# A change to a kernel

A Trainium2 kernel in raw Bass. Each change is traced through the code before it is run; then its result is given, and at the end why.

## The inputs

From the reference program:

~~~python
D_MODEL = 1024
BATCH = 1
SEQ = 256
DEPTH = 2
CHUNK = 64
Q_BLOCK = 128
N_A_LAYERS = DEPTH // 2
N_B_LAYERS = DEPTH - N_A_LAYERS
DIFF_HEADS = 8
DIFF_HEAD_DIM = D_MODEL // (2 * DIFF_HEADS)
DIFF_V_DIM = 2 * DIFF_HEAD_DIM
SB_HEADS = 16
SB_HEAD_DIM = D_MODEL // SB_HEADS
PEER_HEADS = 8
PEER_N_KEYS = 128
PEER_N_EXPERTS = PEER_N_KEYS * PEER_N_KEYS
PEER_TOPK = 16
PEER_QUERY_DIM = 128
PEER_HALF = PEER_QUERY_DIM // 2
PEER_TOKEN_BLOCK = 128
ROPE_THETA = 10000.0
LN_EPS = 1e-5
RMS_EPS = 1e-5
DEEPNORM_ALPHA = (2.0 * DEPTH) ** 0.25
DEEPNORM_BETA = (8.0 * DEPTH) ** -0.25
DEPTH_2 = 4
N_MIXERS = 3
D_FF = 4 * D_MODEL
RMS_EPS_2 = 1e-6
N_BUCKETS = 32
MAX_DISTANCE = 128
N_BIAS_HEADS = 16
A_HEADS = 16
A_HEAD_DIM = 64
IDX_HEADS = 8
IDX_DIM = 64
TOPK_MAX = 256
A_IN = A_HEADS * A_HEAD_DIM + 2 * A_HEAD_DIM + IDX_HEADS * IDX_DIM + IDX_DIM + IDX_HEADS
B_HEADS = 16
B_KV_HEADS = 4
B_HEAD_DIM = 64
WINDOW = 128
B_IN = (B_HEADS + 2 * B_KV_HEADS) * B_HEAD_DIM
def setup_inputs(seed=0):
    out = dict(first_inputs(seed))
    for name, value in second_inputs(seed + 1).items():
        if name != "x":
            out[name + "_2"] = value
    return out
def setup_inputs(seed=0):
    import zlib
    import numpy as np
    out = dict(_drawn_inputs(seed))
    spreads = {}
    factors = {'a_q_gain_2': 8.0,
     'a_k_gain_2': 8.0,
     'b_q_gain_2': 8.0,
     'b_k_gain_2': 8.0,
     'c_q_a_gain_2': 8.0,
     'c_kv_a_gain_2': 8.0,
     'c_q_gain_2': 8.0,
     'c_k_gain_2': 8.0}
    for name, (base, spread) in spreads.items():
        noise = np.random.default_rng([zlib.crc32(name.encode()), seed]).standard_normal(out[name].shape)
        drawn = base * np.exp(spread * noise) if base else spread * noise
        out[name] = __import__('jax').numpy.asarray(drawn.astype(out[name].dtype))
    for name, factor in factors.items():
        out[name] = (out[name] * factor).astype(out[name].dtype)
    return out
~~~

## The kernel

This version passes the check below. Parts that the changes do not touch are left out, as marked.

~~~python
import itertools
import math
from contextlib import ExitStack
import numpy as np
import concourse.bass as bass
from concourse import mybir
F32 = mybir.dt.float32
F32R = mybir.dt.float32r
U32 = mybir.dt.uint32
I32 = mybir.dt.int32
ALU = mybir.AluOpType
ACT = mybir.ActivationFunctionType
AX = mybir.AxisListType
P = 128
T = 256
NT = T // P
D = 1024
KB = D // P
BANK = 512
SLOTS = 4
SLOT_COLS = 512
FF = 4 * D
FB = FF // P
HD = 64
HEADS = 16
DIFF_V = 128
PEER_HEADS, PEER_KEYS, TOPK, SEL = 8, 128, 16, 128
IDX_HEADS, K_SEL = 8, 64
KV_HEADS = 4
Q_RANK, KV_RANK, NOPE, ROPE, QK = 256, 128, 64, 32, 96
# ... lines 31 to 63 left out
ROUTE_AT = (1, 3, 4, 6)
ROPE_COLS = 2304
# ... lines 66 to 71 stand in the diff
STICK_TURN, PIECE_COLS = 8, 256
STICK_PIECES = (10, 11, 13, 14, 16, 17, 19, 20, 22, 23, 25, 26)
# ... lines 74 to 102 left out
def constants():
    c = np.zeros((P, CONST_WIDTH), np.float32)
    def put(name, value):
        at, width = CONST_COLS[name]
# ... lines 107 to 120 left out
    ang = np.arange(T, dtype=np.float32)[:, None] * inv[None, :]
# ... lines 122 to 140 left out
        before = self.total
# ... lines 142 to 145 left out
        self.bank, self.filled, self.freed, self.free = bank, filled, freed, freed - 1
class Chunk:
    def columns(self, k, at, w):
        return self.view[:, k, at:at + w]
class HalvedChunk(Chunk):
    def columns(self, k, at, w):
        if w == SLOT_COLS:
            return self.halves[:, :, k, :]
        return self.halves[:, at // PIECE_COLS, k, at % PIECE_COLS:at % PIECE_COLS + w]
def build(nc, A, out):
    es = ExitStack()
    with es:
# ... lines 158 to 211 left out
        sums = sb("sums", [P, 64])
# ... lines 213 to 219 left out
        ang = sb("ang", [P, NT, 4, ROPE])
        keysT = heads_arena[:, KB * T + D:KB * T + 2 * D].rearrange("p (h k) -> p h k", h=PEER_HEADS)
        scores = y[:, :, 0:2048]
        peer_qT = heads_arena[:, 0:D].rearrange("p (b t) -> p b t", t=P)
# ... lines 224 to 253 left out
        psum = [es.enter_context(nc.psum_tensor(f"psum{b}", [P, BANK], F32)) for b in range(8)]
        rel_bias = sb("rel_bias", [P, HEADS])
        neg_sink = sb("neg_sink", [P, HEADS])
# ... lines 257 to 263 left out
        def small_at(name):
            at, width = SMALL_COLS[name]
            return small[:, at:at + width]
# ... lines 267 to 275 left out
        psum_filled = [sem(f"psum_filled{b}") for b in range(8)]
        psum_freed = [sem(f"psum_freed{b}") for b in range(8)]
# ... lines 278 to 287 left out
        bias_read = sem("bias_read")
# ... lines 289 to 324 left out
        angle_ready = sem("angle_ready")
        sine_ready = sem("sine_ready")
# ... lines 327 to 347 left out
        def group(bank, times=1, fill=True):
            g = Group(bank, fills[bank] + 1, frees[bank] + 1)
            fills[bank] += times if fill else 0
            frees[bank] += times
            return g
# ... lines 353 to 445 left out
        class Piece:
# ... lines 447 to 454 left out
            def columns(self, k, at=0, w=PIECE_COLS):
                return self.view[:, k, at:at + w]
        class KeptPiece:
# ... lines 458 to 461 left out
            def columns(self, k, at=0, w=PIECE_COLS):
                return self.view[:, k, at:at + w]
        class PlacedPiece:
# ... lines 465 to 468 left out
            def columns(self, k, at=0, w=PIECE_COLS):
                return self.views[k // 4][:, k % 4, at:at + w]
# ... lines 471 to 474 left out
        def maps_turned(t, banks):
            parts = [([maps[t][:, b + j, 0, :] for j in range(4)], xT[:, b:b + 4, t * P:(t + 1) * P]) for b in (0, 4)]
            return Turn(parts, banks)
        def diff_turned(t, banks):
            qs = [([y[:, t, (b + j) * P:(b + j + 1) * P] for j in range(4)], diff_q[t][:, b:b + 4, :]) for b in (0, 4)]
            return Turn(qs + turn_tile(y[:, :, D:2 * D], diff_k, t), banks)
        class Second:
            def __init__(self):
                self.t, self.norm, self.keys = 1, (0, 1), 16
                self.block = diff_block(1, 0, 2)
                self.turn = diff_turned(1, (3, 4, 5, 6))
                n = HEADS // 2
                self.probs0, self.done0 = probs_ready.plan(HEADS), unit_done.plan(n)
                self.s, self.turned = [], []
                for j in range(n):
                    self.s.append([group(2 + m) for m in range(2)])
                    self.turned.append(group(4 + j % 2))
                self.values = [group(6 + j % 2, fill=False) for j in range(n // 2)]
                self.o_turn = maps_turned(1, (4, 5))
                self.out = self.o_turn.done
                half_release[:] = [(psum_filled[self.block[-1].bank], self.block[-1].filled)] * 2
                self.o = [Piece(src, n, 2 + n % 2) for n, src in enumerate(column_pieces(A["w_o_a"][0], 0)[0:2])]
# ... lines 497 to 499 left out
                self.peer_q = [Piece(src, n, 2 + n % 2) for n, src in enumerate(column_pieces(A["peer_w_q"][0], 0)[0:2])]
                self.peer_q += [KeptPiece(peer_chunks[1], n, 2 + n) for n in range(2)]
                self.scores = [group(4 + b) for b in range(4)]
        class Stick:
            def __init__(self, t):
                self.t, self.norm, self.keys, banks = t, (2, t), 32, (2 * t, 2 * t + 1)
# ... lines 506 to 510 left out
                queries = column_pieces(A["w_q_b"][0], 0)
# ... lines 512 to 526 left out
            def heads(self, b):
# ... lines 528 to 585 left out
        diff_out_blocks = [(c, 0, n * SLOT_COLS, SLOT_COLS, 0, group(1 + n)) for n, c in enumerate(diff_out_chunks)]
        later_blocks[3] = diff_block(1, 3, 3)
        peer_turn = Turn(turn_tile(x, xT, 0), (4, 5))
# ... lines 589 to 600 stand in the diff
        for run in LN_RUNS:
            ln_root[run] = root_asked.plan()
            if run == (0, 0):
                diff_root.append(root_asked.plan())
# ... lines 605 to 608 left out
        kept_o = in_weights(A["w_o_b"][0], 0, 3, second.peer_q[3].group)
        mixed.append(plan_mixed(1))
        ln_in[EARLY_RUNS[0]] = plan_rows()
        stick = [Stick(0)]
        mixed.append(plan_mixed(2))
        ln_in[EARLY_RUNS[1]] = plan_rows()
        stick.append(Stick(1))
        mixed.append(plan_mixed(3))
        ln_in[EARLY_RUNS[2]] = plan_rows()
# ... lines 618 to 624 stand in the diff
        for slot, buffers in ((1, (6, 7)), (2, (0, 1))):
            picks = [n for n in range(WINDOWS * SEL) if n % GATHER_SLOTS in buffers]
# ... lines 627 to 633 left out
        for run, groups in ln_in.items():
# ... lines 635 to 771 left out
        def _(sp):
# ... lines 773 to 775 left out
            def load_chunks(chunks):
                for c in chunks:
                    if c.after:
                        sp.wait_ge(*c.after)
                    sp.dma_start(c.to, c.src).then_inc(c.sem, 16)
            def load_weights(p, first=0, last=None):
                load_chunks(p.chunks[first:last])
            def load_seam_chunk(c):
                sp.wait_ge(*c.after)
                for ks, loaded in ((slice(0, KB // 2), seam_half_loaded), (slice(KB // 2, KB), c.sem)):
                    sp.dma_start(c.to[:, ks, :], c.src[:, ks, :]).then_inc(loaded, 16)
# ... lines 787 to 797 left out
            def load_ln_rows():
                turned = gain_turn.last
                sp.wait_ge(psum_filled[turned.bank], turned.filled)
# ... lines 801 to 812 left out
            def load_keys(layer):
                sp.dma_start(keysT, A["peer_sub_keys"][layer]).then_inc(keys_loaded, 16)
# ... lines 815 to 832 left out
            for src, rows in ((A["norm_mix"], 4 * KB), (A["norm_mlp"], 4 * KB), (A["c_q_a_gain"], 2), (A["c_kv_a_gain"], 1)):
                sp.dma_start(norm_gains[gain_at:gain_at + rows, :],
                             src.rearrange("n (k p) -> (n k) p", p=P)).then_inc(bias_read, 16)
                gain_at += rows
            sp.dma_start(pos_i[:, :], A["positions"][0].rearrange("(t p) -> p t", p=P),
                         allow_slow_non_contiguous=True).then_inc(bias_read, 16)
            sp.dma_start(rel_bias[0:N_BUCKETS, :], A["rel_bias"]).then_inc(bias_read, 16)
# ... lines 840 to 843 left out
            load_chunks(diff_out_chunks[1:2])
            load_chunks(peer_chunks)
# ... lines 846 to 852 stand in the diff
            load_stick(second.o[0:2])
            load_stick(second.peer_q[0:2])
            scored = second.scores[3]
            sp.wait_ge(psum_filled[scored.bank], scored.filled)
            load_keys(1)
            for s in stick:
                load_stick(s.pieces[0:2])
                if s.t == 0:
                    load_chunks([kept_o])
                    for n in range(2):
                        used = second.o[2 + n].group
                        sp.wait_ge(psum_filled[used.bank], used.filled)
# ... lines 865 to 886 left out
            for t in range(NT):
                for half, g in enumerate(layers[-1].mlp.down[t]):
                    columns = slice(half * BANK, (half + 1) * BANK)
                    sp.wait_ge(psum_freed[g.bank], g.freed)
                    sp.dma_start(out[0, t * P:(t + 1) * P, columns], x[:, t, columns]).then_inc(stored, 16)
            sp.wait_ge(stored, 16 * 2 * NT)
        @block.tensor
        def _(pe):
            def bank_free(g):
                if g.free > 0:
                    pe.wait_ge(psum_freed[g.bank], g.free)
            def copied(g):
                pe.wait_ge(psum_freed[g.bank], g.freed)
            def turns(turn, first=0, last=None):
                for srcs, dst, g in turn.groups[first:last]:
# ... lines 902 to 906 left out
                    mm.then_inc(psum_filled[g.bank], 1)
            def project(blocks, block0=0, turned=None, source=xT, in_parts=False, second_half=None):
                slot_chunk = None
                for n, (c, c0, _, w, t, g) in enumerate(blocks):
# ... lines 911 to 918 left out
                    for k in range(c.rows):
# ... lines 920 to 923 left out
                        if n == 0 and turned and k % 4 == 0:
                            copied(turned[k // 4])
                        if in_parts and k % (KB // FIRST_PARTS) == 0:
                            pe.wait_ge(first_loaded[k * FIRST_PARTS // KB], 32)
# ... lines 928 to 940 stand in the diff
                turns(turn)
            def turn_prepared(turn, n):
# ... lines 943 to 945 left out
            def map_scores(g, t, h, nk):
                rows = slice(HD * (h % 2), HD * (h % 2) + HD)
                pe.matmul(psum[g.bank][:, 0:nk], diff_q[t][rows, h // 2, :], diff_k[rows, h // 2, 0:nk], start=True, stop=True)\
                    .then_inc(psum_filled[g.bank], 1)
            def attend(att, kind, first=0, last=NT * HEADS, turn=None):
                q, k, v = heads_of(kind)
                for i in range(first, last + 4):
                    if i < last:
                        h, t, nk = unit(i)
                        g = att.s[i]
                        if kind == "latent":
# ... lines 957 to 960 left out
                            pe.matmul(psum[g.bank][:, 0:nk], q(h, t), k(h, nk), start=True, stop=True)\
                                .then_inc(psum_filled[g.bank], 1)
# ... lines 963 to 965 left out
                        elif i % 2 == 0:
                            bank_free(g)
                            pe.matmul(psum[g.bank][:, 0:2 * nk], qT[:, h // 2, t * P:(t + 1) * P], paired_keys(kind, h, nk),
                                      start=True, stop=True).then_inc(psum_filled[g.bank], 1)
# ... lines 970 to 973 left out
                    if first <= i - 2 < last:
# ... lines 975 to 981 left out
                        mm.then_inc(psum_filled[g.bank], 1)
# ... lines 983 to 998 left out
            def turned_piece(c, t):
                to = piece_loaded_to(c)
# ... lines 1001 to 1004 left out
                mm.then_inc(psum_filled[c.group.bank], 1)
            def piece(c, t):
                to = piece_loaded_to(c)
                for k in range(KB):
                    mm = pe.matmul(to[:, 0:PIECE_COLS], xT[:, k, t * P:(t + 1) * P], c.columns(k), start=(k == 0), stop=(k == KB - 1))
                mm.then_inc(psum_filled[c.group.bank], 1)
            def stick_scores(s, b):
# ... lines 1012 to 1021 left out
                mm.then_inc(psum_filled[g.bank], 1)
            def stick_later(s, b):
# ... lines 1024 to 1033 left out
                mm.then_inc(psum_filled[g.bank], 1)
            def stick_values(s, b):
                heads, e = s.heads(b), stick_e[s.t][b % 2]
# ... lines 1037 to 1040 left out
                for n, h in enumerate(heads):
                    to = psum[g.bank][HD * (h % 2):HD * (h % 2) + HD, h // 2 % 4 * P:(h // 2 % 4 + 1) * P]
# ... lines 1043 to 1046 left out
            def stick_step(s, pair):
# ... lines 1048 to 1061 left out
                for j, first in enumerate(STICK_AT[t]):
                    both = (2 * j, 2 * j + 1)
# ... lines 1064 to 1075 left out
            def late_step(s, pair):
# ... lines 1077 to 1085 left out
                if QUERY_PIECES <= pair < QUERY_PIECES + 4:
                    if pair == QUERY_PIECES:
                        copied(s.peer_turn.last)
                    turned_piece(s.peer_q[pair - QUERY_PIECES], t)
                if pair == QUERY_SCORES:
                    pe.wait_ge(keys_loaded, s.keys)
                    for c in s.peer_q:
                        copied(c.group)
# ... lines 1094 to 1106 stand in the diff
                    turns(s.turn)
                for j, first in enumerate(SECOND_AT):
                    turned = s.turned[j]
                    if pair == first:
# ... lines 1111 to 1113 left out
                        for m, g in enumerate(s.s[j]):
                            bank_free(g)
                            map_scores(g, t, 2 * j + m, T)
                    if pair == first + 2:
# ... lines 1118 to 1123 left out
                        mm.then_inc(psum_filled[turned.bank], 1)
# ... lines 1125 to 1137 left out
                    turns(s.o_turn)
            def first_queries():
# ... lines 1140 to 1158 stand in the diff
            def rows_everywhere(run, n):
                g, row0 = ln_in[run][n], n // 2 * ROW_BLOCKS + run[0] * KB + n % 2 * 4
                pe.wait_ge(ln_rows_loaded, 32)
                bank_free(g)
# ... lines 1163 to 1165 left out
                mm.then_inc(psum_filled[g.bank], 1)
# ... lines 1167 to 1178 left out
            def early_input(l, pair):
                if pair == EARLY_TURN:
                    turn_normed(l.x_turn[0], l.normed0)
                if EARLY_CHUNK <= pair < EARLY_CHUNK + KB // 2:
                    c, c0, _, w, t, g = l.in0[0][0]
                    if pair == EARLY_CHUNK:
                        pe.wait_ge(weight_loaded[c.slot], c.loaded)
                        bank_free(g)
# ... lines 1187 to 1191 left out
                    if pair == EARLY_CHUNK + KB // 2 - 1:
                        mm.then_inc(psum_filled[g.bank], 1)
            def experts():
# ... lines 1195 to 1200 stand in the diff
                        else:
                            stick_step(stick[w - 1], pair)
                        if w < WINDOWS - 1:
                            late_step(late[w], pair)
                        if w > 0 and EARLY_ROWS <= pair < EARLY_ROWS + 4:
                            rows_everywhere(EARLY_RUNS[w - 1], pair - EARLY_ROWS)
                        if w < WINDOWS - 1 and LATE_ROWS <= pair < LATE_ROWS + 4:
                            rows_everywhere(late[w].norm, pair - LATE_ROWS)
# ... lines 1209 to 1215 left out
            def index_scores(index):
                t = index.t
                for h, g in enumerate(index.s):
                    half = slice(HD * (h % 2), HD * (h % 2) + HD)
                    bank_free(g)
                    pe.matmul(psum[g.bank][:, 0:(t + 1) * P], qT[half, KB + h // 2, t * P:(t + 1) * P],
                              kT[half, 1, 0:(t + 1) * P], start=True, stop=True).then_inc(psum_filled[g.bank], 1)
# ... lines 1223 to 1350 left out
            def attended_out(l, t):
                groups = l.att.v[t * HEADS // l.att.per:(t + 1) * HEADS // l.att.per]
# ... lines 1353 to 1388 left out
            pe.wait_ge(bias_read, 16 * 6)
            turns(gain_turn)
            bank_free(bias_row_group)
            pe.matmul(psum[bias_row_group.bank][0:HEADS, 0:384], rel_bias[0:N_BUCKETS, :],
                      const_at("bucket_of")[0:N_BUCKETS, :], start=True, stop=True)\
                .then_inc(psum_filled[bias_row_group.bank], 1)
# ... lines 1395 to 1412 left out
        def _(act):
            def filled(g):
                act.wait_ge(psum_filled[g.bank], g.filled)
            def turns(turn, scales=None, first=0, last=None):
                for n, (srcs, dst, g) in enumerate(turn.groups[first:last]):
# ... lines 1418 to 1420 left out
                    act.activation(dst, src, ACT.Copy, scale=scales[n] if scales else 1.0).then_inc(psum_freed[g.bank], 1)
            def outputs(blocks, to):
                for _, _, at, w, t, g in blocks:
                    filled(g)
                    act.activation(to(t, at, w), psum[g.bank][:, 0:w], ACT.Copy).then_inc(psum_freed[g.bank], 1)
# ... lines 1426 to 1430 left out
            def exps(att, sink0=None, first=0, last=NT * HEADS):
                for u in range(first, last):
                    h, t, nk = unit(u)
                    act.wait_ge(psum_freed[att.s[u].bank], att.s[u].freed)
                    if u >= 3:
                        act.wait_ge(psum_filled[att.t[u - 3].bank], att.t[u - 3].filled)
# ... lines 1437 to 1444 left out
            def then(ins):
                steps[0] += 1
                ins.then_inc(act_step, 1)
                return steps[0]
# ... lines 1449 to 1470 left out
            def stick_outputs(s, half):
                act.wait_ge(unit_done.sem, s.done0 + (half + 1) * s.n // 2)
                g = s.out[half]
                act.activation(stick_oT[s.t][:, 4 * half:4 * half + 4, :], psum[g.bank][:, :].rearrange("p (b t) -> p b t", t=P),
                               ACT.Copy).then_inc(psum_freed[g.bank], 1)
            def stick_piece(s, n, kind):
# ... lines 1477 to 1480 left out
                if kind == 0:
                    last = act.activation(stick_kT[:, 2 * n:2 * n + 2, t * P:(t + 1) * P], pairs, ACT.Copy)
                elif kind == 1:
                    for r in range(2):
                        rows = slice(HD * r, HD * r + HD)
                        last = act.activation(stick_q[t][rows, 2 * n:2 * n + 2, r, :], pairs[rows, :, :], ACT.Copy, scale=HD ** -0.5)
# ... lines 1487 to 1496 stand in the diff
                t = s.t
# ... lines 1498 to 1501 left out
                for j, first in enumerate(STICK_AT[t]):
                    both = (2 * j, 2 * j + 1)
                    if pair == first + 1:
                        exps_done[0] = stick_exps_of_scores(s, both)
# ... lines 1506 to 1511 left out
            def late_step(s, pair):
# ... lines 1513 to 1516 left out
                if QUERY_PIECES < pair <= QUERY_PIECES + 4:
# ... lines 1518 to 1520 left out
                    act.activation(peer_qT[:, 2 * n:2 * n + 2, :], psum[g.bank][:, 0:PIECE_COLS].rearrange("p (b t) -> p b t", t=P),
                                   ACT.Copy).then_inc(psum_freed[g.bank], 1)
# ... lines 1523 to 1540 left out
            def gate(w, h):
                e = slice(h * TOPK, (h + 1) * TOPK)
                act.wait_ge(gate_asked.sem, w * PEER_HEADS + h + 1)
# ... lines 1544 to 1558 left out
            def last_pick(n):
                k = n % SEL
                act.wait_ge(dotted.sem, n + 1)
                act.activation(gelu[:, k:k + 1], dots[:, k:k + 1], ACT.Gelu).then_inc(gelu_given.sem, 1)
# ... lines 1563 to 1586 stand in the diff
                    squares(0, y[:, 0, D:2 * D])
                if pair == EARLY_ROOT_IN + 1:
# ... lines 1589 to 1591 left out
            def experts():
                for w in range(WINDOWS):
                    for pair in range(PAIRS_IN_TILE):
# ... lines 1595 to 1598 left out
                        if w == WINDOWS - 1 and pair >= EARLY_SQUARES:
                            early_input(layers[0], pair)
# ... lines 1601 to 1609 stand in the diff
                            gate(w, h + 2)
# ... lines 1611 to 1614 left out
            def squares(t, to):
                act.activation(to, x[:, t, :], ACT.Square, accum_out=sums[:, t:t + 1])\
# ... lines 1617 to 1625 left out
            def high_part(m, q, i=0):
# ... lines 1627 to 1632 left out
                act.activation(split_piece[n][0][:, :], raw_piece[n], ACT.Copy).then_inc(high_ready.sem, 1)
            def split_input(l, t):
                for j, (_, dst, g) in enumerate(l.mlp_turn[t].groups):
                    act.wait_ge(psum_freed[g.bank], g.freed)
                    act.activation(split_x[0][:, 4 * j:4 * j + 4, t * P:(t + 1) * P], dst, ACT.Copy).then_inc(x_high.sem, 1)
            def mlp(l):
                m = l.mlp
                def hidden_high_part(n, i=0):
# ... lines 1641 to 1643 left out
                    for b, g in enumerate(m.up[n]):
                        act.activation(hidden[:, n % 2, b * T:(b + 1) * T], psum[g.bank][:, T:2 * T], ACT.Copy).then_inc(hidden_copied.sem, 1)
# ... lines 1646 to 1664 left out
            def keys_apart(part, t, at, pairs):
# ... lines 1666 to 1668 left out
                heads = psum[g.bank][:, 0:P * pairs].rearrange("p (b t) -> p b t", t=P)
                to = kT[:, at:at + 2 * pairs, here].rearrange("p (b r) t -> p b r t", r=2)
# ... lines 1671 to 1736 left out
            def latent(l):
# ... lines 1738 to 1746 left out
                def keys(t, first=0, last=None):
                    for _, _, at, w, _, g in l.kv_blocks[t][first:last]:
# ... lines 1749 to 1753 left out
                        act.activation(k96[:, t, h * QK:(h + n) * QK].rearrange("p (h d) -> p h d", d=QK)[:, :, 0:NOPE],
                                       src[:, :, 0:NOPE], ACT.Copy).then_inc(psum_freed[g.bank], 1)
# ... lines 1756 to 1815 left out
        def _(dve):
            steps = [0]
            def then(ins):
                steps[0] += 1
                ins.then_inc(dve_step, 1)
                dve.wait_ge(dve_step, steps[0])
# ... lines 1822 to 1827 left out
            def filled(g):
                dve.wait_ge(psum_filled[g.bank], g.filled)
            def copied(g):
                dve.wait_ge(psum_freed[g.bank], g.freed)
# ... lines 1832 to 1861 left out
            def attend(att, kind, mask0=None, sink0=None, first=0, last=NT * HEADS, between=None):
                scale = QK ** -0.5 if kind == "latent" else HD ** -0.5
                for i in range(first, last + 5):
# ... lines 1865 to 1893 left out
                    if u >= first and (u + 1) % att.per == 0:
# ... lines 1895 to 1903 left out
                        to = y if kind == "diff" else o
# ... lines 1905 to 1914 left out
            def layer_norm(k, t):
# ... lines 1916 to 1929 left out
                for n, op in enumerate((ALU.mult, ALU.mult, ALU.add, ALU.add)):
                    g, part = ln_in[k, t][n], x[:, t, n % 2 * BANK:(n % 2 + 1) * BANK]
                    if n == 2:
                        yield
# ... lines 1934 to 1937 left out
                        copied(ln_in[k, t][2])
                    dve.tensor_tensor(part, part, psum[g.bank][:, :], op).then_inc(psum_freed[g.bank], 1)
# ... lines 1940 to 1946 stand in the diff
                    found = [mark(dve.max(v[:, n:n + 8], row)) for row, v, _ in chains]
                    for (row, v, i), m in zip(chains, found):
# ... lines 1949 to 1985 left out
                dve.wait_ge(routed.sem, w * PEER_HEADS + h + 1)
            def shares(w, h):
                e = slice(h * TOPK, (h + 1) * TOPK)
                dve.wait_ge(gate_given.sem, w * PEER_HEADS + h + 1)
# ... lines 1990 to 2032 left out
            def stick_step(s, pair):
                t = s.t
                for j, first in enumerate(STICK_AT[t]):
                    both = (2 * j, 2 * j + 1)
# ... lines 2037 to 2058 left out
            def norm_given(l, n, root, to):
                roots(l.root[root], 1)
                dve.tensor_scalar(to, x[:, n % NT, :], rstd[:, 0:1], None, ALU.mult).then_inc(normed.sem, 1)
# ... lines 2062 to 2097 left out
            def second_step(s, pair):
                for at, n, half in SECOND_ROPES:
                    if pair == at:
                        block, heads = later_blocks[1] if n == 1 else s.block, SLOT_COLS // HD // 2
                        last = (at, n, half) == SECOND_ROPES[-1]
                        rope(block, half * heads, (half + 1) * heads, in_ready.sem if last else None)
                        if last:
                            dve.wait_ge(in_ready.sem, diff_in0 + 3)
                for j, first in enumerate(SECOND_AT):
                    turned, probsT = s.turned[j], second_probsT[j % 2]
# ... lines 2108 to 2116 left out
                    if pair == first + 4:
# ... lines 2118 to 2120 left out
                        dve.tensor_copy(probsT, psum[turned.bank][:, :].rearrange("p (b t) -> p b t", t=P)).then_inc(psum_freed[turned.bank], 1)
# ... lines 2122 to 2129 left out
            def experts():
# ... lines 2131 to 2135 left out
                rope(later_blocks[2])
                dve.wait_ge(x_loaded, 16)
# ... lines 2138 to 2147 stand in the diff
                shares(0, 1)
                dve.wait_ge(bias_written, 16)
                second_norm = sublayer_norm(second.t)
                for w in range(WINDOWS):
                    for pair in range(PAIRS_IN_TILE):
# ... lines 2153 to 2167 left out
                        if w == 0:
                            second_step(second, pair)
                            if pair in SECOND_NORM_STEPS:
                                next(second_norm, None)
                        elif w <= NT:
                            stick_step(stick[w - 1], pair)
                        if w <= NT:
                            late_step(late[w], pair)
                            if pair == STICK_NORM_STEPS[0]:
                                norm = layer_norm(*late[w].norm)
                            if pair in STICK_NORM_STEPS:
# ... lines 2179 to 2188 stand in the diff
                        elif w < WINDOWS - 1:
                            if pair == ROUTE_NEXT[0]:
                                steps = routes(w + 1)
                            if pair in ROUTE_NEXT:
                                next(steps, None)
# ... lines 2194 to 2221 left out
            def queries(l, t, done=None):
                copied((l.in0 if t == 0 else l.in1)[1][-1][-1])
                normalise(y[:, t, 0:D].rearrange("p (n d) -> p n d", d=HD), HEADS, HD, l.root[f"q{t}"], (), RMS_EPS_2,
                          sq_at(t, HEADS, HD), done=done)
# ... lines 2226 to 2236 left out
            def window_keys(l, t, done=None):
                copied((l.in0 if t == 0 else l.in1)[2][-1][-1])
                v = y[:, t, D:D + KV_HEADS * HD].rearrange("p (n d) -> p n d", d=HD)
                gains = [(0, small_at(name)) for name in ("b_k_gain", "b_q_gain")]
                normalise(v, KV_HEADS, HD, l.root[f"k{t}"], gains, RMS_EPS_2, sq_at(t, KV_HEADS, HD))
                for r in range(2):
                    last = dve.tensor_copy(kdup[:, t, :].rearrange("p (n r d) -> p n r d", r=2, d=HD)[:, :, r, :], v)
                    if r == 0 or done is None:
                        then(last)
                    else:
# ... lines 2247 to 2252 stand in the diff
                    then(dve.tensor_scalar(a, const_at("inv_freq"), pos_f[:, t:t + 1], None, ALU.mult))
                    then(dve.tensor_scalar(k, a, 1.0 / (2 * math.pi), ROUNDER, ALU.mult, ALU.add))
                    then(dve.tensor_scalar(k, k, -ROUNDER, None, ALU.add))
                    for c in (TWO_PI_1, TWO_PI_2, TWO_PI_3):
                        then(dve.scalar_tensor_tensor(a, k, -c, a, ALU.mult, ALU.add))
                    then(dve.tensor_scalar(ang[:, t, 1, 0:half], a, PI_BELOW, -PI_BELOW, ALU.min, ALU.max))
                    then(dve.scalar_tensor_tensor(k, a, -1.0, a, ALU.mult, ALU.min))
                    last = dve.tensor_scalar(ang[:, t, 1, half:ROPE], k, math.pi / 2, None, ALU.add)
# ... lines 2261 to 2266 stand in the diff
                    then(dve.tensor_copy(ang[:, t, 0, :].rearrange("p (r d) -> p r d", r=2), over(c, 2)))
                    then(dve.tensor_scalar(ang[:, t, 3, 0:half], s, -1.0, None, ALU.mult))
                    then(dve.tensor_copy(ang[:, t, 3, half:ROPE], s))
# ... lines 2270 to 2284 left out
            def latent_heads(l, t, part, done=None):
                rows, to = (y[:, t, 0:HEADS * QK], qT) if part == "q" else (k96[:, t, :], kT)
# ... lines 2287 to 2309 left out
            def mlp(l):
                m = l.mlp
                def square(n, i=0):
                    both, sq = hidden[:, n % 2, :], squared[:, n % 2, :]
# ... lines 2314 to 2319 left out
                    dve.scalar_tensor_tensor(sq, both, 0.0, both, ALU.max, ALU.mult).then_inc(hidden_squared.sem, 1)
# ... lines 2321 to 2370 left out
            def selected(l):
                queries(l, 0, prepared.sem)
# ... lines 2373 to 2378 left out
                queries(l, 1, prepared.sem)
                select(1)
            def window(l):
# ... lines 2382 to 2385 left out
                queries(l, 1, prepared.sem)
# ... lines 2387 to 2426 left out
        def _(pool):
            def gathers(w):
                rows = A["peer_uv"].rearrange("l e d -> (l e) d")
                for k in range(SEL):
                    n, h = w * SEL + k, k // TOPK
                    if k % TOPK == 0:
                        pool.wait_ge(routed.sem, w * PEER_HEADS + h + 1)
                    if n >= GATHER_SLOTS:
                        pool.wait_ge(value_mixed.sem, n - GATHER_SLOTS + 1)
                    elif n in ring_free:
                        pool.wait_ge(psum_filled[ring_free[n].bank], ring_free[n].filled)
# ... lines 2438 to 2463 left out
            def then(ins):
                steps[0] += 1
                ins.then_inc(pool_step, 1)
                pool.wait_ge(pool_step, steps[0])
            def latent_heads(rows, to, t, scale, first, gain, done):
                v = rows[:, t, 0:HEADS * QK].rearrange("p (h d) -> p h d", d=QK)
                r = to[:, :, t * P:t * P + ROPE]
                turned, half = v[:, :, NOPE:QK], ROPE // 2
# ... lines 2472 to 2477 left out
                pool.tensor_tensor(turned, turned, r, ALU.add).then_inc(done, 1)
            before = None
            for l in layers:
                if l.kind == 2:
                    pool.wait_ge(heads_rooted.sem, l.rooted + 1)
                    latent_heads(y, qT, 1, rstd[:, HEADS:2 * HEADS], NOPE, small_at("c_q_gain"), second_rotated.sem)
                    pool.wait_ge(heads_rooted.sem, l.rooted + 2)
                    latent_heads(k96, kT, 1, rstd[:, 2 * HEADS:3 * HEADS], 0, small_at("c_k_gain"), second_rotated.sem)
# ... lines 2486 to 2540 left out
~~~

## The check

Each version is built for the chip and then run in the instruction-level simulator with its race detector on. The run must end, and the outputs must be finite and agree with the reference within bounds. A version can fail by a data race, a semaphore race, a deadlock, NaN or inf, wrong values, a read of memory that it has not written, or a refusal by the build. The simulator fills memory that was never written with NaN and refuses most reads of bytes that still belong to an earlier tile.

## Change 1, to the kernel above

~~~diff
--- before.py
+++ after.py
@@ -66,6 +66,10 @@
 SECOND_COPY, SECOND_TURN, SECOND_O_TURN = 5, 7, 34
 SECOND_ROPES = ((1, 1, 0), (2, 1, 1), (6, 0, 0), (7, 0, 1))
 SECOND_AT = (9, 11, 13, 15, 17, 19, 21, 23)
+SECOND_BLOCK = 1
+HEAD_PAIRS_AT = {1: 0, 2: 8, 3: 12}
+FIRST_ROUTE_AT = (3, 4, 5, 6)
+ANGLES_AT = 50
 SECOND_NORM_STEPS, SECOND_NORM_ROOT = (30, 31, 33, 34), 32
 PAIRS_IN_TILE = SEL // 2
 NORM_ADD, NORM_STEPS, NORM_ROOT = 2, (3, 5, 6, 7), 4
@@ -589,12 +593,13 @@
         released = diff_out_blocks[0][-1]
         peer_chunks = [halved_chunk(A["peer_w_q"][0], 0, high_heads, high_heads_loaded, 32, (psum_filled[released.bank], released.filled)),
                        in_weights(A["peer_w_q"][0], 1, 3, later_blocks[3][-1])]
-        peer_q = [group(6)]
+        peer_q = [group(6), group(7)]
         peer_scores = [group(0), group(1)]
         for n, bank in ((4, 2), (5, 3), (1, 4)):
             later_blocks[n] = diff_block(1, n, bank)
-        peer_q.append(group(7))
-        peer_scores += [group(5), group(6)]
+        pair_q, pair_scores = {}, {}
+        for heads in HEAD_PAIRS_AT:
+            pair_q[heads], pair_scores[heads] = group(7), group(7)
         ring_free = {0: diff_out_blocks[1][-1], 2: later_blocks[4][-1], 4: later_blocks[5][-1], 6: later_blocks[1][-1]}
         ln_root, ln_done = {}, {}
         diff_root = [root_asked.plan()]
@@ -618,7 +623,8 @@
         late = [second] + stick
         for s in late:
             ln_in[s.norm] = s.rows
-        scores_at = [peer_scores] + [s.scores for s in late]
+        scores_at = [[peer_scores[0], peer_scores[1]] + [pair_scores[heads] for heads in (1, 1, 2, 2, 3, 3)]]
+        scores_at += [[s.scores[1]] * 4 + [s.scores[3]] * 4 for s in late]
         slot_release[0] = half_release[1 - stick[1].peer_q[0].half]
         kept_until = stick[1].o[1].group
         slot_release[3] = (psum_filled[kept_until.bank], kept_until.filled)
@@ -846,7 +852,7 @@
             load_ln_rows()
             sp.wait_ge(x_ready, 1)
             load_kept(0, A["w_o_a"][0], 2)
-            queried = peer_q[0]
+            queried = pair_q[1]
             sp.wait_ge(psum_filled[queried.bank], queried.filled)
             sp.wait_ge(bias_written, 16)
             load_kept(1, A["w_o_a"][0], 3)
@@ -928,13 +934,21 @@
                         mm = pe.matmul(psum[g.bank][:, 0:w], source[:, block0 + k, t * P:(t + 1) * P],
                                        c.columns(k, c0, w), start=(k == 0), stop=(k == c.rows - 1))
                     mm.then_inc(psum_filled[g.bank], 1)
-            def query_chunk(c, g):
+            def queries_of(c, g, heads):
                 pe.wait_ge(c.sem, c.loaded)
                 bank_free(g)
-                for j in range(SLOT_COLS // P):
+                for j, h in enumerate(heads):
                     for k in range(KB):
-                        mm = pe.matmul(psum[g.bank][:, j * P:(j + 1) * P], c.columns(k, j * P, P),
+                        mm = pe.matmul(psum[g.bank][:, j * P:(j + 1) * P], c.columns(k, h % 4 * P, P),
                                        xT[:, k, 0:P], start=(k == 0), stop=(k == KB - 1))
+                mm.then_inc(psum_filled[g.bank], 1)
+            def scores_of_heads(g, heads):
+                bank_free(g)
+                for c in range(2):
+                    for j, h in enumerate(heads):
+                        at = (c * len(heads) + j) * P
+                        mm = pe.matmul(psum[g.bank][:, at:at + P], peer_qT[c * HD:(c + 1) * HD, h, :],
+                                       keysT[c * HD:(c + 1) * HD, h, :], start=True, stop=True)
                 mm.then_inc(psum_filled[g.bank], 1)
             def turn_normed(turn, n):
                 pe.wait_ge(normed.sem, n + 1)
@@ -1094,13 +1108,14 @@
                     scores_of(s.scores)
             def second_step(s, pair):
                 c, _, _, w, t, g = s.block
-                if pair < KB // 2:
-                    if pair == 0:
+                n = pair - SECOND_BLOCK
+                if 0 <= n < KB // 2:
+                    if n == 0:
                         bank_free(g)
-                    for k in (2 * pair, 2 * pair + 1):
+                    for k in (2 * n, 2 * n + 1):
                         mm = pe.matmul(psum[g.bank][:, 0:w], xT[:, k, t * P:(t + 1) * P], c.columns(k, 0, w),
                                        start=(k == 0), stop=(k == KB - 1))
-                    if pair == KB // 2 - 1:
+                    if n == KB // 2 - 1:
                         mm.then_inc(psum_filled[g.bank], 1)
                 if pair == SECOND_TURN:
                     pe.wait_ge(in_ready.sem, diff_in0 + 3)
@@ -1140,19 +1155,26 @@
                 pe.wait_ge(*ln_done[0, 0])
                 turns(peer_turn)
                 copied(peer_turn.last)
-                query_chunk(peer_chunks[0], peer_q[0])
+                for h in range(2):
+                    queries_of(peer_chunks[0], peer_q[h], (h,))
                 pe.wait_ge(keys_loaded, 16)
-                copied(peer_q[0])
-                scores_of(peer_scores[0:2])
+                for h in range(2):
+                    copied(peer_q[h])
+                    scores_of_heads(peer_scores[h], (h,))
                 project([later_blocks[n] for n in (4, 5, 1)])
-                query_chunk(peer_chunks[1], peer_q[1])
-                copied(peer_q[1])
-                scores_of(peer_scores[2:4], 4)
-            def scores_of(groups, head0=0):
+            def first_step(pair):
+                for heads, at in HEAD_PAIRS_AT.items():
+                    both = (2 * heads, 2 * heads + 1)
+                    if pair == at:
+                        queries_of(peer_chunks[heads // 2], pair_q[heads], both)
+                    if pair == at + 2:
+                        copied(pair_q[heads])
+                        scores_of_heads(pair_scores[heads], both)
+            def scores_of(groups):
                 for b, g in enumerate(groups):
                     bank_free(g)
                     for j in range(4):
-                        h, c = head0 + b // 2 * 4 + j, b % 2
+                        h, c = b // 2 * 4 + j, b % 2
                         mm = pe.matmul(psum[g.bank][:, j * P:(j + 1) * P], peer_qT[c * HD:(c + 1) * HD, h, :],
                                        keysT[c * HD:(c + 1) * HD, h, :], start=True, stop=True)
                     mm.then_inc(psum_filled[g.bank], 1)
@@ -1195,6 +1217,7 @@
                 for w in range(WINDOWS):
                     for pair in range(PAIRS_IN_TILE):
                         if w == 0:
+                            first_step(pair)
                             second_step(second, pair)
                         elif w == WINDOWS - 1:
                             early_input(layers[0], pair)
@@ -1487,10 +1510,27 @@
                 else:
                     last = act.activation(y[:, t, 2 * D + n * PIECE_COLS:2 * D + (n + 1) * PIECE_COLS], src, ACT.Copy)
                 last.then_inc(psum_freed[g.bank], 1)
-            def scores_of(groups, t, head0=0):
+            def queries_of(g, heads):
+                filled(g)
+                act.activation(peer_qT[:, heads[0]:heads[-1] + 1, :], psum[g.bank][:, 0:P * len(heads)].rearrange("p (b t) -> p b t", t=P),
+                               ACT.Copy).then_inc(psum_freed[g.bank], 1)
+            def scores_of_heads(g, heads):
+                filled(g)
+                n = len(heads) * PEER_KEYS
+                to = scores[:, 0, :].rearrange("p (c k) -> p c k", c=2)[:, :, heads[0] * PEER_KEYS:heads[0] * PEER_KEYS + n]
+                act.activation(to, psum[g.bank][:, 0:2 * n].rearrange("p (c k) -> p c k", c=2), ACT.Copy)\
+                    .then_inc(psum_freed[g.bank], 1)
+            def first_step(pair):
+                for heads, at in HEAD_PAIRS_AT.items():
+                    both = (2 * heads, 2 * heads + 1)
+                    if pair == at + 1:
+                        queries_of(pair_q[heads], both)
+                    if pair == at + 3:
+                        scores_of_heads(pair_scores[heads], both)
+            def scores_of(groups, t):
                 for b, g in enumerate(groups):
                     filled(g)
-                    at = (b % 2 * PEER_HEADS + head0 + b // 2 * 4) * PEER_KEYS
+                    at = (b % 2 * PEER_HEADS + b // 2 * 4) * PEER_KEYS
                     act.activation(scores[:, t, at:at + BANK], psum[g.bank][:, :], ACT.Copy)\
                         .then_inc(psum_freed[g.bank], 1)
             def stick_step(s, pair):
@@ -1563,24 +1603,20 @@
                 act.wait_ge(weights_ready.sem, LAST_PAIR + n % 2 + 1)
                 make_diagonal(n)
             def first_queries():
-                def queries(n):
-                    g = peer_q[n]
-                    filled(g)
-                    act.activation(peer_qT[:, 4 * n:4 * n + 4, :], psum[g.bank][:, :].rearrange("p (b t) -> p b t", b=4),
-                                   ACT.Copy).then_inc(psum_freed[g.bank], 1)
                 root(ln_root[0, 0], 1)
                 outputs([later_blocks[3]], to_y)
                 turns(peer_turn)
-                act.wait_ge(angle_ready, 1)
-                act.activation(ang[:, :, 2, 0:ROPE], ang[:, :, 1, 0:ROPE], ACT.Sin).then_inc(sine_ready, 1)
-                queries(0)
-                scores_of(peer_scores[0:2], 0)
+                for h in range(2):
+                    queries_of(peer_q[h], (h,))
+                for h in range(2):
+                    scores_of_heads(peer_scores[h], (h,))
                 gate(0, 0)
                 outputs([later_blocks[n] for n in (4, 5)], to_y)
                 gate(0, 1)
                 outputs([later_blocks[1]], to_y)
-                queries(1)
-                scores_of(peer_scores[2:4], 0, 4)
+            def sines():
+                act.wait_ge(angle_ready, 1)
+                act.activation(ang[:, :, 2, 0:ROPE], ang[:, :, 1, 0:ROPE], ACT.Sin).then_inc(sine_ready, 1)
             def early_input(l, pair):
                 if pair == EARLY_SQUARES:
                     act.wait_ge(*ln_done[3, 0])
@@ -1601,9 +1637,12 @@
                         elif w > 0 and pair == NORM_ROOT:
                             root(ln_root[EARLY_RUNS[w - 1]], 1)
                         if w == 0:
+                            first_step(pair)
                             second_step(second, pair)
                         elif w <= NT:
                             stick_step(stick[w - 1], pair)
+                        elif pair == ANGLES_AT + 1:
+                            sines()
                         if w <= NT:
                             late_step(late[w], pair)
                         if pair % PAIRS == ROUTE_AT[-1] and h + 2 < PEER_HEADS:
@@ -1940,7 +1979,7 @@
                 dve.wait_ge(*ln_done[k, t])
             def route(w, h):
                 t = w % NT
-                copied(scores_at[w][1 if h < 4 else 3])
+                copied(scores_at[w][h])
                 tops, places = (a.rearrange("p (h c k) -> p h c k", c=2, k=TOPK) for a in (top_v, top_i))
                 s = [scores[:, t, (c * PEER_HEADS + h) * PEER_KEYS:(c * PEER_HEADS + h + 1) * PEER_KEYS] for c in range(2)]
                 def best_eight(chains, n):
@@ -2138,10 +2177,6 @@
                 add_to_x(diff_out_blocks, ALPHA)
                 whole(layer_norm(0, 0))
                 rope(later_blocks[3])
-                dve.wait_ge(bias_read, 16 * 6)
-                angles()
-                dve.tensor_tensor(small_at("c_k_gain")[:, 0:NOPE], small_at("c_k_gain")[:, 0:NOPE], small_at("c_q_gain")[:, 0:NOPE], ALU.mult)
-                then(dve.tensor_scalar(neg_sink[:, :], small_at("b_sinks"), -1.0, None, ALU.mult))
                 whole(route(0, 0))
                 whole(route(0, 1))
                 shares(0, 0)
@@ -2179,10 +2214,14 @@
                                 next(norm, None)
                         if w == WINDOWS - 1:
                             early_input(layers[0], pair)
+                            if pair == ANGLES_AT:
+                                turned = angles()
+                            if pair in (ANGLES_AT, ANGLES_AT + 2):
+                                next(turned, None)
                         if h + 2 < PEER_HEADS:
                             if at == 0:
                                 steps = route(w, h + 2)
-                            if at in ROUTE_AT:
+                            if at in (FIRST_ROUTE_AT if w == 0 and h == 0 else ROUTE_AT):
                                 next(steps, None)
                             if at == PAIRS - 1:
                                 shares(w, h + 2)
@@ -2247,6 +2286,9 @@
                         last.then_inc(done, 1)
             def angles():
                 half = ROPE // 2
+                dve.wait_ge(bias_read, 16 * 6)
+                dve.tensor_tensor(small_at("c_k_gain")[:, 0:NOPE], small_at("c_k_gain")[:, 0:NOPE], small_at("c_q_gain")[:, 0:NOPE], ALU.mult)
+                then(dve.tensor_scalar(neg_sink[:, :], small_at("b_sinks"), -1.0, None, ALU.mult))
                 then(dve.tensor_copy(pos_f[:, :], pos_i[:, :]))
                 for t in range(NT):
                     a, k = ang[:, t, 0, 0:half], ang[:, t, 3, 0:half]
@@ -2261,6 +2303,7 @@
                     if t < NT - 1:
                         then(last)
                 last.then_inc(angle_ready, 1)
+                yield
                 dve.wait_ge(sine_ready, 1)
                 for t in range(NT):
                     s, c = ang[:, t, 2, 0:half], ang[:, t, 2, half:ROPE]
~~~

### Trace

1. The hunks, in order.
- Constants: `SECOND_BLOCK = 1`, `HEAD_PAIRS_AT = {1: 0, 2: 8, 3: 12}`, `FIRST_ROUTE_AT`, `ANGLES_AT = 50`.
- Plan: `peer_q` on banks 6, 7; `peer_scores` on 0, 1; `pair_q`, `pair_scores` all on bank 7.
- `scores_at`: one group per head.
- SP: `queried = pair_q[1]`.
- PE: `queries_of`, `scores_of_heads` replace `query_chunk`.
- PE `second_step`: block matmuls start one pair later.
- PE `first_queries` handles heads 0, 1; new `first_step`; `scores_of` loses `head0`.
- PE `experts` calls `first_step` in window 0.
- ACT: `queries_of`, `scores_of_heads`, `first_step` write `peer_qT`, `scores`.
- ACT `first_queries` shortened; Sin moves to `sines`.
- ACT `experts` calls `first_step` and `sines`.
- DVE `route` waits on `scores_at[w][h]`.
- DVE: `bias_read` wait, `angles()`, gain product and `neg_sink` leave the prologue.
- DVE `experts`: `angles` stepped in the last window; `FIRST_ROUTE_AT`.
- `angles` takes in the wait and two operations, and yields.

2. Bank 7 counts. Let f be the fill count of `peer_q[1]`. The plan gives `pair_q[1]` f+1, `pair_scores[1]` f+2, `pair_q[2]` f+3, `pair_scores[2]` f+4, `pair_q[3]` f+5, `pair_scores[3]` f+6. PE fills them at pairs 0, 2, 8, 10, 12, 14. ACT frees them at pairs 1, 3, 9, 11, 13, 15. Both orders equal the plan order, and each PE function begins its writes after `bank_free(g)`.

3. Does `Second` meet these groups? Its `values` use `group(6 + j % 2, fill=False)` and its `scores` use bank 7. The line that builds `second` is left out; `Second` reads `peer_chunks[1]`, so it follows line 589, and the diff context up to `ring_free` holds no such call, so it is planned after the new groups. The first unit is `SECOND_AT[0] = 9`, and the first values group is on bank 6. The first bank 7 group is `values[1]`, which belongs to later units. The pair of its first write is left out. The last pair date, 15, lies ahead of `SECOND_AT[3] + 2 = 17`.

4. Banks 5 and 6 lose the two score groups; counts are derived by `group`, and `Second.turn` on banks 3 to 6 follows with `free = freed - 1`. The removed `copied(peer_q[1])` after the projections guarded only the second scores, and its counterpart is `copied(pair_q[heads])`.

5. Weight columns. `c.columns(k, h % 4 * P, P)` with `peer_chunks[heads // 2]`: heads 0, 1 take chunk 0 at 0 and 128; pair 1 takes chunk 0 at 256 and 384; pairs 2 and 3 take chunk 1 at 0 to 511. For `HalvedChunk`, `at = 256` gives half 1, offset 0. SP overwrites space in `load_kept(1, ...)` after `queried`; the last reader of chunk 0 is now `pair_q[1]`, and the wait follows it. Can SP stall PE here? `pair_q[1]` is filled at pair 0 and needs chunk 0 only, loaded earlier in the SP stream. Later readers of chunk 1 are `KeptPiece` users in `late_step`, which release it later still.

6. Routing dates. `PAIRS` is left out; `SEL // 2 = 64` pairs over 8 heads gives 8 per head. Head 2 is routed at `at` 3 to 6 of pairs 0 to 7, after ACT frees `pair_scores[1]` at pair 3. Head 3 starts at pair 9 on the same group. Head 4 starts at pair 17, after the copy at pair 11; head 6 at pair 33, after 15. For later windows `[s.scores[1]] * 4 + [s.scores[3]] * 4` reproduces `1 if h < 4 else 3`. ACT's `gate(w, h + 2)` at `ROUTE_AT[-1] = 6` equals the last of `FIRST_ROUTE_AT`, so no cycle forms there.

7. Score layout. ACT copies `psum[:, 0:2 * n]` as `(c k)` into `scores[:, 0, :]` viewed with `c=2`, 1024 columns each, at `heads[0] * 128`. For pair 2, n = 256: columns 512 to 767 and 1536 to 1791. `route` reads `(c * 8 + h) * 128`, which for h = 4 is 512 and 1536. PE writes `at = (c * len(heads) + j) * P`, matching. The arithmetic is right, and ACT may read PSUM.

8. Aliases. `peer_qT` is `heads_arena[:, 0:D]` and `scores[:, 0, :]` is `y[:, 0, 0:2048]`; both are now written as late as pairs 13 and 15. `Second` works on `y[:, 1]`, `diff_q[1]`, `diff_k`, `maps[1]`. Whether those share `heads_arena[:, 0:D]` is left out. SP's `load_keys(1)` waits on `second.scores[3]`, filled after pair 14 if `QUERY_SCORES` is later; that constant is left out.

9. PE `scores_of_heads`, instruction by instruction. For head 0 on bank 0:
- c = 0: `lhsT = peer_qT[0:64, 0, :]`, `rhs = keysT[0:64, 0, :]`, output columns 0 to 127, all 128 partitions.
- c = 1: `lhsT = peer_qT[64:128, 0, :]`, `rhs = keysT[64:128, 0, :]`, output columns 128 to 255, same bank, same partitions.
No wait stands between the two: `bank_free(g)` precedes both loops and `then_inc` follows them. The Trainium skill, "TensorE: Matmul & The Clock Gate", states that the row tile follows the operands' start partition and that matmuls in distinct row groups run concurrently, starting a few nanoseconds apart. These two sit at rows 0 and 64.

10. Is that concurrency legal in one bank? The Trainium skill, "PSUM — Partial Sum Buffer", says different row tiles may not access one bank at the same time, that software has to synchronise them, and that such writes into one bank and quadrant raised the collision error from 4 fp32 columns per matmul. Here each writes 128 columns. The old `scores_of` takes `c = b % 2` per group, so a bank held only one row tile; `map_scores` likewise puts the two halves on `group(2 + m)`. The new function drops that separation. In-order completion of matmuls does not prevent the overlap. The conflict recurs on bank 1 for head 1, and on bank 7 at pairs 2, 10 and 14, between j = 1 of c = 0 and j = 0 of c = 1.

11. Accumulation bits. Each score matmul has `start=True, stop=True`, and query groups in one bank run one after the other over k, so cleared bits harm nothing.

12. Angles. In the last window DVE at pair 50 waits `bias_read` 96 and raises `angle_ready`; ACT at pair 51 runs `sines`; DVE resumes at pair 52 on `sine_ready`. ACT's `elif` is reached for w > NT; `plan_mixed(3)` and `w <= NT` indicate four windows, so w = 3. The other readers of `neg_sink`, `c_k_gain` and `ang` lie in later layers, and their waits are in part left out. `pos_i` is covered by the moved wait.

13. Forecast. Step 10 gives a fault present on every schedule, first at head 0 in `first_queries`, ahead of any possible alias trouble from steps 3 and 8. The version is expected to fail as a PSUM bank conflict between two unsynchronised TensorE row-tile writes. The doubt is whether the detector tracks two writes from the same engine, or whether the build refuses them first.

Verdict before the run: it fails with a data race (chance of passing: 30 in 100).

### Result

The version failed with a data race.

~~~text
PsumBankConflict: PSUM bank conflict (core 0): PE WRITE(psum0) and the earlier PE WRITE(psum0) both use PSUM bank 0, partitions 0-31, and nothing orders them: the earlier instruction is PE instruction #181 and engine PE is only synchronized with PE instructions through #172. PSUM collision: two Tensor Engine matmuls from different row tiles (stationary operands at SBUF partitions 0 and 64, tiling mode 64x128) write the same PSUM bank quadrant (partitions 0-127 and 0-127) without ordering. The PE array runs different row tiles of one tiling mode concurrently; on trn2 this is NRT error 1004 (PSUM_COLLISION) at 4 or more fp32 columns per matmul and silently wrong sums at 1-2 columns.
Prior Instruction I-838 :  PE Matmult wait:S[psum_freed0]>=8 out=[dt.float32@psum0_set:[[512, 128], [1, 128]]] in=[dt.float32@heads_arena_53_set+3072:[[8192, 64], [1, 128]], dt.float32@heads_arena_53_set:[[8192, 64], [1, 128]]] start_tensor_calc=True stop_tensor_calc=True tile_size=(64, 128) tile_position=(0, 0) 
Current Instruction I-839 :  PE Matmult out=[dt.float32@psum0_set+128:[[512, 128], [1, 128]]] in=[dt.float32@heads_arena_53_set+527360:[[8192, 64], [1, 128]], dt.float32@heads_arena_53_set+524288:[[8192, 64], [1, 128]]] start_tensor_calc=True stop_tensor_calc=True tile_size=(64, 128) tile_position=(64, 0)  update:S[psum_filled0]++1
~~~

## Trying a fix

Step 10 found this fault. I-838 and I-839 are head 0's c = 0 and c = 1 matmuls in `scores_of_heads`, row tiles 0 and 64, bank 0, unordered; the same loop serves banks 1 and 7. A counted completion between the halves orders all five groups.

~~~diff
--- before.py
+++ after.py
@@ -595,10 +595,13 @@
                        in_weights(A["peer_w_q"][0], 1, 3, later_blocks[3][-1])]
         peer_q = [group(6), group(7)]
-        peer_scores = [group(0), group(1)]
+        def halved_group(bank):
+            fills[bank] += 1
+            return group(bank)
+        peer_scores = [halved_group(0), halved_group(1)]
         for n, bank in ((4, 2), (5, 3), (1, 4)):
             later_blocks[n] = diff_block(1, n, bank)
         pair_q, pair_scores = {}, {}
         for heads in HEAD_PAIRS_AT:
-            pair_q[heads], pair_scores[heads] = group(7), group(7)
+            pair_q[heads], pair_scores[heads] = group(7), halved_group(7)
         ring_free = {0: diff_out_blocks[1][-1], 2: later_blocks[4][-1], 4: later_blocks[5][-1], 6: later_blocks[1][-1]}
         ln_root, ln_done = {}, {}
@@ -950,4 +953,7 @@
                         mm = pe.matmul(psum[g.bank][:, at:at + P], peer_qT[c * HD:(c + 1) * HD, h, :],
                                        keysT[c * HD:(c + 1) * HD, h, :], start=True, stop=True)
+                    if c == 0:
+                        mm.then_inc(psum_filled[g.bank], 1)
+                        pe.wait_ge(psum_filled[g.bank], g.filled - 1)
                 mm.then_inc(psum_filled[g.bank], 1)
             def turn_normed(turn, n):
~~~

PE now starts the c = 1 row tile only after the last c = 0 matmul completes. Each score group plans two fills and one free, so `g.filled` is the second half's count and ACT still reads the finished bank; free counts stay. The wait needs nothing from another engine. The remaining risk is a hidden fault in left-out lines, such as an alias of `peer_qT` or a moved wait. Chance of passing: 79 in 100.

The patched version passed the check.

The passing run confirms that the wait on `psum_filled` between the halves removes the conflict, and that its extra count fits the plan; the patched version was not run on a chip. The patch cures the fault: the c = 1 matmuls start after the c = 0 matmuls have completed. It gives up the overlap of the two row tiles. All five groups share the mended loop, so none is left to mend.

## Why change 1 failed

The deciding rule comes from the Trainium skill, "PSUM — Partial Sum Buffer": different row tiles may not use one bank at the same time, so disjoint columns do not help, and software must order them. At 128 columns per matmul a trn2 chip would raise `PSUM_COLLISION`, so the harm is real. The earlier `scores_of` was safe because `c = b % 2` gave each group one row tile.

The trace in hindsight. Steps 9 and 10 decided the case, and the runs bear them out. The failing run settles step 13's doubt: the build accepts both matmuls and the detector tracks two writes by PE. That run stopped before the repeats on banks 1 and 7. Steps 3, 6, 8 and 12 rested in part on left-out lines (`values` dates, `PAIRS`, aliases, later waits). The patched version keeps the planned banks, the dates and the moved angles, and it passed, so those doubts brought no failure under the check. Step 2's fill counts hold for the failing version only: in the patched version each score group takes two fills, so the bank 7 counts become f+1, f+3, f+4, f+6, f+7 and f+9, while the free counts are as before.

To carry over. When a change packs several matmul outputs into one PSUM bank, compare the start partitions of their operands: matmuls from different row tiles of one tiling mode that would write the same bank quadrant need separate banks, or a wait or an explicit drain between them, even at disjoint columns.
